# A change to a kernel

A Trainium2 kernel in raw Bass. Each change is traced through the code before it is run; then its result is given, and at the end why.

## The inputs

From the reference program:

~~~python
D_MODEL = 1024
BATCH = 1
SEQ = 512
DEPTH = 2
MIX_WIDTH = D_MODEL
ATTN_WIDTH = MIX_WIDTH // 2
POOL_WIDTH = MIX_WIDTH - ATTN_WIDTH
HEAD_DIM = 64
N_HEADS = ATTN_WIDTH // HEAD_DIM
N_KV_HEADS = 2
GROUP = N_HEADS // N_KV_HEADS
KV_WIDTH = N_KV_HEADS * HEAD_DIM
WINDOW = 128
BLOCK = 128
ROT_DIM = HEAD_DIM // 4
ROPE_THETA = 500000.0
POOL_WINDOWS = (2, 4, 8, 16)
N_POOL_GROUPS = len(POOL_WINDOWS)
POOL_GROUP_WIDTH = POOL_WIDTH // N_POOL_GROUPS
IN_WIDTH = ATTN_WIDTH + 2 * KV_WIDTH + POOL_WIDTH
D_FF = ((int(np.ceil(8 * D_MODEL / 3)) + 255) // 256) * 256
N_MOD = 6
EPS = 1e-6
NEG_INF = -1e30
DEPTH_2 = 1
HG_HEADS = 8
HG_DK = 128
HG_DV = D_MODEL // HG_HEADS
HG_DIM_K = HG_HEADS * HG_DK
HG_DIM_V = HG_HEADS * HG_DV
RET_HEADS = 4
RET_DK = 256
RET_DV = 256
RET_DIM_K = RET_HEADS * RET_DK
RET_DIM_V = RET_HEADS * RET_DV
ROPE_BASE = 10000.0
MAX_POS_OFFSET = 4096
CHUNK = 64
N_GROUPS = 4
EXPERTS_PER_GROUP = 8
N_EXPERTS = N_GROUPS * EXPERTS_PER_GROUP
def setup_inputs(seed=0):
    out = dict(first_inputs(seed))
    for name, value in second_inputs(seed + 1).items():
        if name != "x":
            out[name + "_2"] = value
    return out
def setup_inputs(seed=0):
    import zlib
    import numpy as np
    out = dict(_drawn_inputs(seed))
    spreads = {}
    factors = {'sinks': 2.987, 'b_group_2': 4.411, 'b_router_2': 2.768}
    for name, (base, spread) in spreads.items():
        noise = np.random.default_rng([zlib.crc32(name.encode()), seed]).standard_normal(out[name].shape)
        drawn = base * np.exp(spread * noise) if base else spread * noise
        out[name] = __import__('jax').numpy.asarray(drawn.astype(out[name].dtype))
    for name, factor in factors.items():
        out[name] = (out[name] * factor).astype(out[name].dtype)
    return out
~~~

## The kernel

This version passes the check below. Parts that the changes do not touch are left out, as marked.

~~~python
from contextlib import ExitStack
import concourse.bass as bass
import concourse.mybir as mybir
import numpy as np
from concourse.alu_op_type import AluOpType as ALU
F32 = mybir.dt.float32
I32 = mybir.dt.int32
F32R = mybir.dt.float32r
ACT = mybir.ActivationFunctionType
AXX = mybir.AxisListType.X
P = 128
D = 1024
KD = D // P
S = 512
T = S // P
LAYERS = 2
# ... lines 17 to 26 left out
RING = 4
# ... lines 28 to 38 left out
MOD_GROUPS = [(PRE_MIX, 0)]
# ... lines 40 to 45 left out
        for g, (_, at) in enumerate(MOD_GROUPS):
# ... lines 47 to 55 left out
RH, RDK = 4, 256
LEVELS = 7
ALPHA = 2.0 ** 0.25
RMS_EPS, LN_EPS = 1e-6, 1e-5
COL_Q, COL_F, COL_FB, COL_V, COL_G = 0, 1024, 2048, 3072, 4096
COL_RQ, COL_RK, COL_RV, COL_RG, COL_GA, COL_GB = 5120, 6144, 7168, 8192, 9216, 10240
GROUPS, PER_GROUP, EXPERTS, DE = 4, 8, 32, 512
NL = GROUPS + EXPERTS
CAP = 64
MAX_EXTRA = 16
SLOTS = 3
FIXED, WIDE = 3, 4
ORDER = [0, 1, 2, 3, 7, 8, 4, 9, 10, 5, 11, 12, 6, *range(13, EXPERTS - 1)]
BLOCKS = [(q, b) for q, p in enumerate(ORDER) for b in range(2 if FIXED <= p < FIXED + WIDE else 1)]
STATIC = len(BLOCKS)
LAST_BLOCK = {q: j for j, (q, _) in enumerate(BLOCKS)}
LOOP_SLOT = (EXPERTS - 1) % SLOTS
# ... lines 73 to 80 stand in the diff
C2 = float(np.float32(np.round((TWO_PI - C1) * 2.0**20) / 2.0**20))
C3 = float(np.float32(TWO_PI - C1 - C2))
ROUND = 1.5 * 2.0**23
def unit_freed(n):
# ... lines 85 to 92 left out
        return "mlp_lo", MLP_PIECES * l + 4 * (j + 1)
# ... lines 94 to 99 stand in the diff
    def link(self, ins):
        ins.then_inc(self.sem, 1)
        self.n += 1
        return ins
    def settle(self):
        self.eng.wait_ge(self.sem, self.n)
def shape_constants():
# ... lines 107 to 130 left out
    half = RDK // 2
    inv = 1.0 / (np.float32(10000.0) ** np.linspace(0.0, 1.0, half, dtype=np.float32))
    c["inv2"] = inv.astype(np.float32).reshape(P, 1)
    gamma = 1.0 - 2.0 ** (-5.0 - np.arange(RH, dtype=np.float64))
# ... lines 135 to 141 stand in the diff
def laid_out(inputs):
    columns = lambda a: a.reshape(LAYERS, KD, P).transpose(2, 0, 1)
    rows = lambda *parts: np.repeat(np.concatenate(parts, 1).reshape(LAYERS, 4, 512), 32, 1)
# ... lines 145 to 151 left out
def build(nc, A, K, out, stop=None):
    with ExitStack() as ctx:
        sems = {}
        def sem(name):
            if name not in sems:
                sems[name] = ctx.enter_context(nc.semaphore(name))
            return sems[name]
        arena_size = 53200
        arena_at = (nc.sbuf_base + 31) // 32 * 32
        arena = ctx.enter_context(nc.sbuf_tensor("arena", [P, arena_size], F32))
        top = [0]
        def view(memory, at, shape):
            names = "abcd"[:len(shape)]
            return memory[:, at:at + int(np.prod(shape))].rearrange(
                f"p ({' '.join(names)}) -> p {' '.join(names)}", **dict(zip(names[1:], shape[1:])))
# ... lines 167 to 172 left out
        def take(*shape):
            at = top[0]
            top[0] += int(np.prod(shape))
            assert top[0] <= arena_size, top[0]
            return view(arena, at, shape)
# ... lines 178 to 184 left out
        psum = ctx.enter_context(nc.psum_tensor("psum", [P, 8, 512], F32))
# ... lines 186 to 195 left out
        half = take(1)
        lnv, rstd = take(T), take(T)
# ... lines 198 to 257 left out
        ones = take(P)
# ... lines 259 to 296 left out
        gsig_at = top[0]
# ... lines 298 to 302 left out
        ln_g, ln_b = ln_gb[:, :, 0], ln_gb[:, :, 1]
# ... lines 304 to 307 left out
        logits = take(T, NL)
        iota = take(P)
        before = take(P)
        oh_g, gexp = take(T, GROUPS), take(T, GROUPS)
        picked = take(T, GROUPS, PER_GROUP)
# ... lines 313 to 319 stand in the diff
        steps = take(7)
        key_bias, key, place, blocks_e, wide_e, limit_e = (take(EXPERTS) for _ in range(6))
        pairs = take(EXPERTS, EXPERTS)
# ... lines 323 to 330 stand in the diff
        w2_high_at = top[0]
# ... lines 332 to 363 left out
        w13 = [[view(arena, at, (KD, DE)) for at in pair] for pair in W13_AT]
        w2s = [view(arena, at, (DE // P, D)) for at in W2_AT]
# ... lines 366 to 369 left out
        xrow = view(arena, gsig_at, (2, 512))
        ysb = view(arena, ln1_at, (2, 512))
        xsT = view(arena, ln1_at + 2 * 512, (2, KD // 2, 2 * CAP))
# ... lines 373 to 381 stand in the diff
        for n, (kind, l, j) in enumerate(UNITS):
            twice = kind == "gu" or kind == "mod" and MOD_GROUPS[l][0] == GATES
            arrivals[n % RING] += 32 if twice else 16
            loaded_at.append(arrivals[n % RING])
# ... lines 386 to 398 stand in the diff
            sp.dma_start(ccol, A["c"].rearrange("b (p k) -> p (b k)", p=P)).then_inc(sem("c_in"), 16)
            sp.dma_start(ident, K["ident"]).then_inc(sem("ident_in"), 16)
            def load(n):
                kind, l, j = UNITS[n]
                if n >= RING:
                    name, count = unit_freed(n - RING)
                    sp.wait_ge(sem(name), count)
                slot, done = ring[n % RING], ready[n % RING]
                if kind == "mod":
                    what, at = MOD_GROUPS[l]
                    w = A["ada_w"][at].rearrange("(p k) n -> p k n", p=P)[:, 2 * j:2 * j + 2]
                    dst = slot.rearrange("p (k n) -> p k n", k=2)
                    if what == GATES:
                        for a, c in enumerate((2 * D, 5 * D)):
                            sp.dma_start(dst[:, :, a * D:(a + 1) * D], w[:, :, c:c + D]).then_inc(done, 16)
# ... lines 414 to 455 left out
                hg_units(h, h % 2, ((sem("hgp_mm"), 5 * (h - 2) + 3), (sem("hgp_mm"), 5 * (h - 2) + 5)))
# ... lines 457 to 460 left out
                    waits = (sem("hgp_mm"), f + 3), (sem("hgp_mm"), f + 5)
# ... lines 462 to 485 left out
            def expert_up(e, pair, waits):
                for a, name in enumerate(("w1_2", "w3_2")):
                    sp.wait_ge(*waits[a])
                    sp.dma_start(w13[pair][a].rearrange("p (h c) n -> p h c n", h=2),
                                 A[name][0, e].rearrange("(h p c) n -> p h c n", h=2, p=P)
                                 ).then_inc(sem(f"up{pair}_loaded"), 16)
            def expert_down(e, slot, wait):
                sp.wait_ge(*wait)
                sp.dma_start(w2s[slot], A["w2_2"][0, e].rearrange("(k p) n -> p k n", p=P)
                             ).then_inc(sem(f"down{slot}_loaded"), 16)
# ... lines 496 to 500 left out
            down_first = (merged, mixed, mixed)
# ... lines 502 to 508 stand in the diff
                expert_down(e, q % SLOTS, (sem("y_mm"), freed))
# ... lines 510 to 519 stand in the diff
            if p < GU_PIECES:
# ... lines 521 to 526 left out
        def _(pool):
# ... lines 528 to 578 left out
            with nc.allow_non_contiguous_dma("small loads"):
                for dst, src in (
# ... lines 581 to 583 left out
                        (lb, A["hg_lb_logits_2"][0].rearrange("(h p) -> p h", p=P)),
                        (one_lb, A["hg_lb_logits_2"][1].rearrange("(h p) -> p h", p=P)),
# ... lines 586 to 597 stand in the diff
                    pool.wait_ge(sem("rsc_ready"), 4 * (r - 1))
                pool.dma_start(strip[:, r % 2], K["decay"][r]).then_inc(sem(f"strip{r % 2}_in"), 16)
            pool.wait_ge(sem("merge_mm"), 32)
            for dst, name in ((ln_g[:, 0], "ln1_g_2"), (ln_b[:, 0], "ln1_b_2")):
                pool.dma_start(dst, A[name][0].partition_broadcast(P)).then_inc(sem("ln0_in"), 16)
            for dst, src in ((wr[:, :, 0:GROUPS], A["w_group_2"][0].rearrange("(k p) n -> p k n", p=P)),
# ... lines 604 to 610 stand in the diff
                pool.dma_start(dst, A[name][0].partition_broadcast(P)).then_inc(sem("ln1_in"), 16)
            def ln_root(i, count):
                pool.wait_ge(sem("ln_stats"), count)
# ... lines 614 to 669 stand in the diff
# ... lines 670 to 899 left out
                features_times(what, hg_piece(b, what), slice(0, P)).then_inc(sem("hgp_mm"), 1)
# ... lines 901 to 1070 left out
            def x1_features(i):
                pe.wait_ge(sem("x1_ready"), i + 1)
# ... lines 1073 to 1075 left out
                    m = nc.tensor.transpose(psum[:, 4 + k // 4, (k % 4) * P:(k % 4 + 1) * P], x[:, i, k * P:(k + 1) * P], ident)
# ... lines 1077 to 1087 stand in the diff
                elif i == 0:
# ... lines 1089 to 1105 left out
                    x1_features(i - 1)
# ... lines 1107 to 1120 stand in the diff
                    pe.wait_ge(sem("xs_ready"), j + (1 - lag))
# ... lines 1122 to 1133 stand in the diff
                m.then_inc(sem("h_mm"), 1)
            def block_gated(j, par, lag, frees=False):
                pe.wait_ge(sem("mg_ready"), j + 1)
                if lag:
                    pe.wait_ge(sem("mgT_ready"), j + (1 - lag))
                for c in range(2):
                    m = nc.tensor.transpose(psum[:, 4 + par, c * P:(c + 1) * P], mg[:, par, c * P:(c + 1) * P], ident)
# ... lines 1141 to 1176 stand in the diff
        def _(act):
# ... lines 1178 to 1188 left out
            def pre_square(n, i):
                act.wait_ge(sem("x_ready" if n else f"x{i}_in"), T * (n - 1) + i + 1 if n else 16)
# ... lines 1191 to 1195 left out
            def to_hT(n, i):
# ... lines 1197 to 1200 left out
                for k in range(KD) if which else range(KD // 2):
# ... lines 1202 to 1204 left out
                    m = nc.scalar.activation(dst[:, i * P:(i + 1) * P], psum[:, b + k // 4, (k % 4) * P:(k % 4 + 1) * P],
                                             ACT.Identity, bias=mod_col[:, l, which, 0, k:k + 1],
                                             scale=mod_col[:, l, which, 1, k:k + 1])
# ... lines 1208 to 1322 left out
                    act.wait_ge(sem("hgp_mm"), 5 * (h - 1) + c + 1)
# ... lines 1324 to 1334 left out
                    act.wait_ge(sem("hgp_mm"), 5 * (HG - 1) + 2 * u + 2)
# ... lines 1336 to 1379 left out
                act.wait_ge(sem("hgp_mm"), 5 * h + (a + 1))
# ... lines 1381 to 1387 left out
                act.wait_ge(sem("hgp_mm"), 5 * h + 5)
# ... lines 1389 to 1530 left out
                merged_split(k)
# ... lines 1532 to 1538 stand in the diff
                    m.then_inc(sem("xT_ready"), 1) if q else C.link(m)
# ... lines 1540 to 1542 left out
            nc.scalar.activation(r4[3], r4[2], ACT.Exp).then_inc(sem("act_consts"), 1)
            def block_silu(j, par, lag):
                act.wait_ge(sem("h_mm"), j + 1)
                if lag:
                    act.wait_ge(sem("mg_ready"), j + (1 - lag))
                nc.scalar.activation(gated[:, par], psum[:, 2 + par, 0:HALF], ACT.Silu).then_inc(sem("silu_ready"), 1)
            def block_xs(j, par, lag):
                act.wait_ge(sem("xs_mm"), j + 1)
                if lag:
                    act.wait_ge(sem("h_mm"), j + (1 - lag))
                nc.scalar.activation(xsT[:, par].rearrange("p k t -> p (k t)"), bank(par), ACT.Copy
                                     ).then_inc(sem("xs_ready"), 1)
            def block_y(j, par, stored):
                act.wait_ge(sem("y_mm"), j + 1)
                if stored is not None:
                    act.wait_ge(sem(f"y{par}_stored"), stored)
                nc.scalar.activation(ysb[:, par], bank(6 + par), ACT.Copy).then_inc(sem("y_taken"), 1)
            block_xs(0, 0, 0)
            for j in range(STATIC):
# ... lines 1562 to 1578 stand in the diff
            v = nc.vector
# ... lines 1580 to 1582 left out
            v.tensor_copy(crep, csil.rearrange("p (k a) -> p k a", a=1).to_broadcast([P, KD, 32])).then_inc(sem("dve_consts"), 1)
# ... lines 1584 to 1601 left out
            def columns(g, b, at):
# ... lines 1603 to 1606 left out
                shift, scale = (mod_col[:, l, what, a].rearrange("p (j r) -> p j r", j=2) for a in range(2))
# ... lines 1608 to 2072 left out
            def norm_stats(i):
                for c in range(2):
                    C.link(v.bn_stats(bn[:, i, c], x[:, i, 512 * c:512 * c + 512]))
                C.settle()
            def layer_norm(i, n, count, done):
                v.bn_aggr(mv[:, i], bn[:, i]).then_inc(sem("ln_stats"), 1)
                dve.wait_ge(sem("ln_stats"), count)
                dve.wait_ge(sem(f"ln{n}_in"), 32)
                C.link(v.scalar_tensor_tensor(out=x[:, i], in0=x[:, i], scalar=mv[:, i, 0:1], in1=ln_g[:, n],
                                              op0=ALU.subtract, op1=ALU.mult))
                C.settle()
                dve.wait_ge(sem("ln_rstd"), count)
                v.scalar_tensor_tensor(out=x[:, i], in0=x[:, i], scalar=rstd[:, i:i + 1], in1=ln_b[:, n],
                                       op0=ALU.mult, op1=ALU.add).then_inc(done, 1)
# ... lines 2087 to 2094 left out
                layer_norm(i, 0, i + 1, sem("x1_ready"))
# ... lines 2096 to 2099 left out
            def over_tiles(a, n):
                return a.rearrange("p (a n) -> p a n", a=1).to_broadcast([P, T, n])
            def first_max(onehot, vals, vmax, n, tmp, least):
# ... lines 2103 to 2109 left out
                C.link(v.tensor_reduce(least, tmp, AXX, ALU.min))
# ... lines 2111 to 2118 stand in the diff
            gmax, least, e_diff, e_exp, e1, e2 = r4
            first_max(oh_g, lgr, gmax, GROUPS, gexp, least)
            v.tensor_tensor(gexp, lgr, last(gmax, GROUPS), ALU.subtract).then_inc(sem("dve_consts"), 1)
# ... lines 2122 to 2132 left out
            v.tensor_tensor(e_diff, e2, e1, ALU.subtract).then_inc(sem("dve_consts"), 1)
            for k in range(2):
                for i in range(T):
                    og = oh_g[:, i].rearrange("p (g a) -> p g a", a=1).to_broadcast([P, GROUPS, PER_GROUP])
# ... lines 2137 to 2143 stand in the diff
            C.link(v.tensor_scalar(e1, e_exp, 1.0, None, ALU.add))
# ... lines 2145 to 2151 left out
            C.settle()
# ... lines 2153 to 2160 stand in the diff
            C.link(v.tensor_tensor(cmp_steps, bc(cnt.rearrange("p (e a) -> p e a", a=1), EXPERTS, 7),
# ... lines 2162 to 2180 left out
# ... lines 2181 to 2186 stand in the diff
# ... lines 2187 to 2192 left out
            C.link(v.tensor_tensor(ge, ge, over_tiles(over_e, EXPERTS), ALU.mult))
# ... lines 2194 to 2208 stand in the diff
            C.link(v.tensor_scalar(table_f[:, TAB_TURNS:], ends[:, EXPERTS - 1:EXPERTS], 1.0, None, ALU.add))
# ... lines 2210 to 2218 left out
            C.link(v.tensor_reduce(at_extra, cmp_ends, AXX, ALU.add))
# ... lines 2220 to 2226 stand in the diff
                    dve.wait_ge(sem("mgT_mm"), j + (1 - lag))
                v.tensor_tensor(mg[:, par], gated[:, par], psum[:, 2 + par, HALF:2 * HALF], ALU.mult
                                ).then_inc(sem("mg_ready"), 1)
            def block_mgT(j, par, lag):
                dve.wait_ge(sem("mgT_mm"), j + 1)
                if lag:
                    dve.wait_ge(sem("y_mm"), j + (1 - lag))
                v.tensor_copy(mgT[:, par].rearrange("p c t -> p (c t)"), psum[:, 4 + par, 0:2 * P]
                              ).then_inc(sem("mgT_ready"), 1)
# ... lines 2236 to 2256 stand in the diff
    nc = _bacc.Bacc("TRN2", target_bir_lowering=False, num_devices=1)
    arrays, A, K = {}, {}, {}
    for name, a in inputs.items():
        a = np.ascontiguousarray(a)
        arrays["in_" + name] = a
        A[name] = nc.dram_tensor("in_" + name, a.shape, mybir.dt.from_np(a.dtype), kind="ExternalInput").ap()
    for name, a in {**shape_constants(), **laid_out(inputs)}.items():
        arrays["const_" + name] = a
        K[name] = nc.dram_tensor("const_" + name, a.shape, F32, kind="ExternalInput").ap()
# ... lines 2266 to 2269 left out
~~~

## The check

Each version is built for the chip and then run in the instruction-level simulator with its race detector on. The run must end, and the outputs must be finite and agree with the reference within bounds. A version can fail by a data race, a semaphore race, a deadlock, NaN or inf, wrong values, a read of memory that it has not written, or a refusal by the build. The simulator fills memory that was never written with NaN and refuses most reads of bytes that still belong to an earlier tile.

## Change 1, to the kernel above

~~~diff
--- before.py
+++ after.py
@@ -73,8 +73,7 @@
 LOOP_FREES = EXPERTS - 1 - SLOTS
 LOOP_PAR, LOOP_USES = STATIC % 2, STATIC // 2
 MAX_BLOCKS = STATIC + MAX_EXTRA
-ROW_BLOCKS = MAX_BLOCKS + 1 + (MAX_BLOCKS + 1) % 2
-Y_BLOCKS = MAX_BLOCKS + MAX_BLOCKS % 2
+ROW_BLOCKS = MAX_BLOCKS + 1
 HALF = DE // 2
 TWO_PI = 2.0 * np.pi
 C1 = 6.28125
@@ -94,6 +93,9 @@
     k0, nk = DOWN_UNITS[j]
     return "mlp_lo", MLP_PIECES * l + GU_PIECES + k0 + nk
 PIECE = 1024
+WEIGHED, SQUARED, NORMED = (1, 2, 4, 7), (3, 6, 9, 11), (5, 8, 10, 12)
+ONEHOTS, RANKS, AT, ENTRIES, X_LIST, Y_LIST, TABLE = 1, 2, 3, 4, 6, 7, 8
+MEAN, SCALED = (1, 2, 3, 5), (4, 6, 7, 8)
 class Chain:
     def __init__(self, eng, sem):
         self.eng, self.sem, self.n = eng, sem, 0
@@ -135,7 +137,8 @@
     dist = np.abs(np.arange(S + 3 * P)[None, :] - 3 * P - np.arange(P)[:, None])
     strip = gamma[:, None, None] ** dist[None] * np.where(dist == 0, 2.0, 1.0) * RDK ** -0.5
     c["iota"] = np.tile(np.arange(P, dtype=np.float32), (P, 1))
-    c["zeros"] = np.zeros((P, D), np.float32)
+    p, n = np.arange(P)[:, None], np.arange(2 * T)[None, :]
+    c["entries"] = np.concatenate([4 * S - 2 * (P * n + p), 4 * S + (p >= CAP)], 1).astype(np.float32)
     c["before"] = (np.arange(P)[:, None] < np.arange(P)[None, :]).astype(np.float32)
     c["decay"] = strip.astype(np.float32)
     return c
@@ -313,7 +316,7 @@
         es, t8 = take(T, PER_GROUP), take(T, PER_GROUP)
         oh_e = take(2, T, PER_GROUP)
         m_k = take(2, T, EXPERTS)
-        m_sum = take(T, EXPERTS)
+        m_sum = take(T + 1, EXPERTS)
         rank = take(T, EXPERTS)
         ge = take(T, EXPERTS)
         cnt, extra, ends, base_e, over_e = (take(EXPERTS) for _ in range(5))
@@ -323,8 +326,21 @@
         cmp_steps = pairs.rearrange("p a b -> p (a b)")[:, 0:EXPERTS * 7].rearrange("p (e m) -> p e m", m=7)
         cmp_ends = pairs[:, 0:MAX_EXTRA]
         r4 = [take(T) for _ in range(6)]
+        x2_sum, minus_mean, ssq2, shift2 = r4[:4]
         wts = take(2, T)
-        slot_f, slot_i = take(2, T), take(2, T)
+        slot_f, slot_at, slot_block = take(2 * T), take(2 * T), take(2 * T)
+        flat_pairs = pairs.rearrange("p a b -> p (a b)")
+        slot_k = [flat_pairs[:, T * EXPERTS * k:T * EXPERTS * (k + 1)].rearrange("p (t e) -> p t e", t=T) for k in range(2)]
+        rank_at = view(arena, gsig_at, (T, EXPERTS))
+        at_k = view(arena, gsig_at + T * EXPERTS, (2 * T, EXPERTS))
+        at_onehot = view(arena, gsig_at + 2 * 512, (2 * T, CAP))
+        block_entry = view(arena, gsig_at + 2 * 512 + 2 * T * CAP, (2 * T, ROW_BLOCKS))
+        entries = take(2 * T + 1)
+        flat_logits = logits.rearrange("p t n -> p (t n)")
+        block_starts = picked.rearrange("p t g e -> p (t g e)")[:, 0:ROW_BLOCKS]
+        entry_f, entry_over = flat_logits[:, 0:ROW_BLOCKS], flat_logits[:, ROW_BLOCKS:2 * ROW_BLOCKS]
+        x_list, y_list = before[:, 0:ROW_BLOCKS].bitcast(I32), before[:, ROW_BLOCKS:2 * ROW_BLOCKS].bitcast(I32)
+        x_now, y_now = take(1).bitcast(I32), take(1).bitcast(I32)
         TAB_LOOP, TAB_TURNS = EXPERTS - 1, EXPERTS + MAX_EXTRA
         table_f, table_i = take(TAB_TURNS + 1), take(TAB_TURNS + 1)
         align()
@@ -373,9 +389,9 @@
         gated, mg = view(arena, masks_at, (2, HALF)), view(arena, masks_at + 2 * HALF, (2, HALF))
         mgT = view(arena, rope2_at, (2, 2, P))
         yg = [[ring[k][:, i * D:(i + 1) * D] for i in range(T)] for k in range(2)]
-        x_sorted = nc.dram_tensor("x_sorted", (ROW_BLOCKS * CAP, D), F32).ap()
+        x1_rows = nc.dram_tensor("x1_rows", (2 * S, 512), F32).ap()
         x_saved = nc.dram_tensor("x_saved", (S, D), F32).ap()
-        y_dram = nc.dram_tensor("y_blocks", (Y_BLOCKS * CAP, D), F32).ap()
+        y_rows = nc.dram_tensor("y_rows", (4 * S, 512), F32).ap()
         ang2, sin_arg, cos_arg, ang2_tmp, pos2_f, pos2_i = (o_hgT[:, a] for a in range(6))
         ready = [sem(f"slot{i}_loaded") for i in range(RING)]
         arrivals, loaded_at = [0] * RING, []
@@ -386,13 +402,10 @@
         def x_done(l, which, i):
             return T * (2 * l + which) + i + 1
         def rows_of(j):
-            if not isinstance(j, int):
-                return bass.ds(j * CAP, CAP)
-            r = j
-            if j < STATIC:
-                q, b = BLOCKS[j]
-                r = ORDER[q] + min(max(ORDER[q] - FIXED, 0), WIDE) + b
-            return slice(r * CAP, (r + 1) * CAP)
+            if j >= STATIC:
+                return j
+            q, b = BLOCKS[j]
+            return ORDER[q] + min(max(ORDER[q] - FIXED, 0), WIDE) + b
         block = ctx.enter_context(nc.Block())
         @block.sync
         def _(sp):
@@ -502,7 +515,7 @@
             for e in range(FIXED):
                 expert_up(e, e, up_first[e])
                 expert_down(e, e, down_first[e])
-            sp.wait_ge(sem("table_ready"), 1)
+            sp.wait_ge(sem("routing_dve"), TABLE)
             for q in range(FIXED, EXPERTS - 1):
                 e, freed = expert_at(ORDER[q]), LAST_BLOCK[q - SLOTS] + 1
                 expert_up(e, q % SLOTS, ((sem("h_mm"), freed),) * 2)
@@ -510,10 +523,25 @@
             turns = sp.value_load(table_i[0:1, TAB_TURNS:TAB_TURNS + 1].bitcast(I32), min_val=1, max_val=MAX_EXTRA)
             with sp.Fori(0, turns) as i:
                 e = sp.value_load(table_i[0:1, bass.ds(TAB_LOOP + i, 1)].bitcast(I32), min_val=0, max_val=EXPERTS - 1)
-                expert_up(e, LOOP_SLOT, ((sem("up_free"), i + 1),) * 2)
-                expert_down(e, LOOP_SLOT, (sem("down_free"), i + 1))
+                sp.wait_ge(sem("up_free"), i + 1)
+                for h in range(2):
+                    for a, name in enumerate(("w1_2", "w3_2")):
+                        src = A[name][0, e].rearrange("(h p c) n -> p h c n", h=2, p=P)
+                        sp.dma_start(w13[LOOP_SLOT][a].rearrange("p (h c) n -> p h c n", h=2)[:, h],
+                                     src[:, h]).then_inc(sem("up_late" if h else f"up{LOOP_SLOT}_loaded"), 16)
+                sp.wait_ge(sem("down_free"), i + 1)
+                src = A["w2_2"][0, e].rearrange("(k p) n -> p k n", p=P)
+                for h in range(2):
+                    sp.dma_start(w2s[LOOP_SLOT][:, 2 * h:2 * h + 2], src[:, 2 * h:2 * h + 2]
+                                 ).then_inc(sem("down_late" if h else f"down{LOOP_SLOT}_loaded"), 16)
+            sp.wait_ge(sem(f"y{1 - LOOP_PAR}_stored"), 16 * ((STATIC + 1) // 2))
+            sp.wait_ge(sem(f"y{LOOP_PAR}_stored"), turns * 16 + 16 * LOOP_USES)
+            y_tokens = y_rows.rearrange("(t h) n -> t (h n)", h=2)
             for i in range(T):
-                sp.wait_ge(sem("x2_ready"), i + 1)
+                for k in range(2):
+                    sp.dma_start(yg[k][i], y_tokens[k * S + i * P:k * S + (i + 1) * P, :]).then_inc(sem(f"rows{i}_in"), 16)
+            for i in range(T):
+                sp.wait_ge(sem("x2_pool" if i < 2 else "x2_dve"), i % 2 + 1)
                 sp.dma_start(out[0, i * P:(i + 1) * P, :], x[:, i]).then_inc(sem("out_done"), 16)
             sp.wait_ge(sem("out_done"), 16 * T)
         def mlp_raw(l, p):
@@ -586,12 +614,6 @@
                         (hg_g, A["hg_norm_g_2"][0].rearrange("(h p) -> p h", p=P)),
                         (ret_g, A["ret_norm_g_2"][0].rearrange("(h p) -> p h", p=P))):
                     pool.dma_start(dst, src).then_inc(sem("const_in"), 16)
-            for n in range(ROW_BLOCKS * CAP // P):
-                if n % 5 == 0:
-                    pool.wait_ge(sem("hgp_mm"), n + 15)
-                pool.dma_start(x_sorted[n * P:(n + 1) * P, :], K["zeros"]).then_inc(sem("zeros_out"), 16)
-            for n in range(STATIC * CAP // P, Y_BLOCKS * CAP // P):
-                pool.dma_start(y_dram[n * P:(n + 1) * P, :], K["zeros"]).then_inc(sem("y_zeros_out"), 16)
             pool.wait_ge(sem("hg_out"), HG + 1)
             for r in range(RH):
                 if r >= 2:
@@ -604,7 +626,7 @@
                              (wr[:, :, GROUPS:NL], A["w_router_2"][0].rearrange("(k p) n -> p k n", p=P)),
                              (bias_r[:, 0:GROUPS], A["b_group_2"][0].partition_broadcast(P)),
                              (bias_r[:, GROUPS:NL], A["b_router_2"][0].partition_broadcast(P)),
-                             (iota, K["iota"]), (before, K["before"])):
+                             (iota, K["iota"]), (before, K["before"]), (entries, K["entries"])):
                 with nc.allow_non_contiguous_dma("small loads"):
                     pool.dma_start(dst, src).then_inc(sem("route_in"), 16)
             for dst, name in ((ln_g[:, 1], "ln2_g_2"), (ln_b[:, 1], "ln2_b_2")):
@@ -614,56 +636,87 @@
                 C.link(g.tensor_scalar(lnv[:, i:i + 1], mv[:, i, 1:2], 1.0, LN_EPS, ALU.mult, ALU.add))
                 C.settle()
                 g.tensor_tensor(rstd[:, i:i + 1], lnv[:, i:i + 1], half, ALU.pow).then_inc(sem("ln_rstd"), 1)
+            def keep_x1(i):
+                pool.wait_ge(sem("x1_ready"), i + 1)
+                pool.dma_start(x1_rows.rearrange("(t h) n -> t h n", h=2)[i * P:(i + 1) * P],
+                               x[:, i].rearrange("p (h n) -> p h n", h=2)).then_inc(sem("x1_kept"), 16)
             for i in range(T):
                 ln_root(i, i + 1)
-            pool.wait_ge(sem("slots_ready"), 1)
-            pool.wait_ge(sem("x1_ready"), T)
-            pool.wait_ge(sem("zeros_out"), 16 * (ROW_BLOCKS * CAP // P))
-            pool.wait_ge(sem("y_zeros_out"), 16 * (Y_BLOCKS * CAP // P - STATIC * CAP // P))
-            for i in range(T):
-                for k in range(2):
-                    pool.indirect_dma_start(
-                        out=x_sorted, out_offset=bass.IndirectOffsetOnAxis(ap=slot_i[:, k, i:i + 1].bitcast(I32), axis=0),
-                        in_=x[:, i], in_offset=None,
-                        bounds_check=ROW_BLOCKS * CAP - 1, oob_is_err=False).then_inc(sem("rows_out"), 16)
-            pool.wait_ge(sem("rows_out"), 2 * T * 16)
-            def block_rows(j, par):
-                for half in range(2):
-                    pool.dma_start(xrow[CAP * half:CAP * half + CAP, par], x_sorted[rows_of(j), 512 * half:512 * half + 512]
-                                   ).then_inc(sem(f"xrow{par}_in"), 16)
-            def store_block(j, par):
-                pool.wait_ge(sem("y_taken"), j + 1)
-                pool.sem_inc(sem("store_order"), 1)
-                for half in range(2):
-                    pool.dma_start(y_dram[rows_of(j), 512 * half:512 * half + 512], ysb[CAP * half:CAP * half + CAP, par]
-                                   ).then_inc(sem(f"y{par}_stored"), 16)
-            block_rows(0, 0)
-            block_rows(1, 1)
+                if i:
+                    keep_x1(i - 1)
+            keep_x1(T - 1)
+            pool.wait_ge(sem("routing_dve"), RANKS)
+            pool.wait_ge(sem("routing_dve"), ONEHOTS)
+            C.link(g.tensor_scalar(rank_at, rank, 1.0 / CAP, 0.5 / CAP - 0.5, ALU.mult, ALU.add))
+            C.settle()
+            C.link(g.tensor_scalar(rank_at, rank_at, ROUND, None, ALU.add))
+            C.settle()
+            C.link(g.tensor_scalar(rank_at, rank_at, ROUND, -float(CAP), ALU.subtract, ALU.mult))
+            C.settle()
+            C.link(g.tensor_tensor(rank_at, rank_at, rank, ALU.add))
+            C.settle()
+            for k in range(2):
+                g.tensor_tensor(at_k[:, T * k:T * k + T], m_k[:, k], rank_at, ALU.mult).then_inc(sem("routing_pool"), 1)
+            pool.wait_ge(sem("routing_dve"), AT)
+            for n in range(2 * T):
+                g.tensor_scalar(at_onehot[:, n], iota[:, 0:CAP], slot_at[:, n:n + 1], None, ALU.is_equal
+                                ).then_inc(sem("routing_pool"), 1)
+            def gather_rows(entry, par):
+                pool.indirect_dma_start(
+                    out=xrow[:, par], out_offset=None, in_=x1_rows,
+                    in_offset=bass.IndirectOffsetOnAxis(ap=entry, axis=0),
+                    bounds_check=2 * S - 1, oob_is_err=False).then_inc(sem(f"xrow{par}_in"), 16)
+            def scatter_rows(entry, par):
+                pool.indirect_dma_start(
+                    out=y_rows, out_offset=bass.IndirectOffsetOnAxis(ap=entry, axis=0),
+                    in_=ysb[:, par], in_offset=None,
+                    bounds_check=4 * S - 1, oob_is_err=False).then_inc(sem(f"y{par}_stored"), 16)
+            def at(entries, j):
+                return entries[:, rows_of(j):rows_of(j) + 1]
+            pool.wait_ge(sem("x1_kept"), 16 * T)
+            pool.wait_ge(sem("routing_dve"), X_LIST)
+            gather_rows(at(x_list, 0), 0)
+            gather_rows(at(x_list, 1), 1)
+            pool.wait_ge(sem("routing_dve"), Y_LIST)
             for j in range(STATIC):
                 if j + 2 <= STATIC:
                     pool.wait_ge(sem("xs_mm"), j + 1)
-                    block_rows(j + 2, j % 2)
-                store_block(j, j % 2)
-            pool.wait_ge(sem("table_ready"), 1)
+                    gather_rows(at(x_list, j + 2), j % 2)
+                pool.wait_ge(sem("y_taken"), j + 1)
+                scatter_rows(at(y_list, j), j % 2)
+            pool.wait_ge(sem("routing_dve"), TABLE)
             turns = pool.value_load(table_i[0:1, TAB_TURNS:TAB_TURNS + 1].bitcast(I32), min_val=1, max_val=MAX_EXTRA)
             with pool.Fori(0, turns) as i:
                 pool.wait_ge(sem("xs_mm"), i + (STATIC + 1))
                 pool.sem_inc(sem("store_order"), 1)
-                block_rows(i + (STATIC + 1), LOOP_PAR)
-                store_block(i + STATIC, LOOP_PAR)
-            pool.wait_ge(sem(f"y{LOOP_PAR}_stored"), turns * 32 + 32 * LOOP_USES)
+                g.tensor_copy(x_now, x_list[:, bass.ds(i + (STATIC + 1), 1)]).then_inc(sem("entry_ready"), 1)
+                pool.wait_ge(sem(f"y{LOOP_PAR}_stored"), i * 16 + 16 * LOOP_USES)
+                pool.sem_inc(sem("store_order"), 1)
+                g.tensor_copy(y_now, y_list[:, bass.ds(i + STATIC, 1)]).then_inc(sem("entry_ready"), 1)
+                pool.wait_ge(sem("entry_ready"), i * 2 + 2)
+                pool.sem_inc(sem("store_order"), 1)
+                gather_rows(x_now, LOOP_PAR)
+                pool.wait_ge(sem("y_taken"), i + (STATIC + 1))
+                pool.sem_inc(sem("store_order"), 1)
+                scatter_rows(y_now, LOOP_PAR)
+            pool.wait_ge(sem(f"xrow{LOOP_PAR}_in"), turns * 16 + 16 * (LOOP_USES + 1))
             pool.sem_inc(sem("store_order"), 1)
-            pool.wait_ge(sem(f"y{1 - LOOP_PAR}_stored"), 32 * ((STATIC + 1) // 2))
-            pool.wait_ge(sem(f"xrow{LOOP_PAR}_in"), turns * 32 + 32 * (LOOP_USES + 1))
-            pool.sem_inc(sem("store_order"), 1)
-            for i in range(T):
-                for k in range(2):
-                    pool.indirect_dma_start(
-                        out=yg[k][i], out_offset=None, in_=y_dram,
-                        in_offset=bass.IndirectOffsetOnAxis(ap=slot_i[:, k, i:i + 1].bitcast(I32), axis=0),
-                        bounds_check=Y_BLOCKS * CAP - 1, oob_is_err=False).then_inc(sem(f"rows{i}_in"), 16)
-            for i in range(T):
-                ln_root(i, T + i + 1)
+            def last_root(i):
+                pool.wait_ge(sem("tail_act"), SQUARED[i])
+                C.link(g.tensor_scalar(lnv[:, i:i + 1], ssq2[:, i:i + 1], 1.0 / D, LN_EPS, ALU.mult, ALU.add))
+                C.settle()
+                C.link(g.tensor_tensor(rstd[:, i:i + 1], lnv[:, i:i + 1], half, ALU.pow))
+                C.settle()
+                g.tensor_tensor(shift2[:, i:i + 1], minus_mean[:, i:i + 1], rstd[:, i:i + 1], ALU.mult).then_inc(sem("ln_rstd"), 1)
+            def last_bias(i):
+                pool.wait_ge(sem("tail_dve"), SCALED[i])
+                g.tensor_tensor(x[:, i], x[:, i], ln_b[:, 1], ALU.add).then_inc(sem("x2_pool"), 1)
+            last_root(0)
+            last_root(1)
+            last_bias(0)
+            last_root(2)
+            last_bias(1)
+            last_root(3)
         @block.tensor
         def _(pe):
             def need(kind, l, j):
@@ -1077,11 +1130,11 @@
                 m.then_inc(sem("xT_mm"), 1)
             def x1_logits(i):
                 if i == 0:
-                    pe.wait_ge(sem("route_in"), 96)
+                    pe.wait_ge(sem("route_in"), 112)
                 pe.wait_ge(sem("xT_ready"), T + i + 1)
                 for k in range(KD):
                     m = nc.tensor.matmul(psum[:, 6, i * NL:(i + 1) * NL], x1T[:, i % 2, k], wr[:, k], start=k == 0, stop=k == KD - 1)
-                m.then_inc(sem("logits_mm"), 1)
+                m.then_inc(sem("routing_mm"), 1)
             for i in range(T):
                 if i >= 2:
                     pe.wait_ge(sem("x_summed"), i - 1)
@@ -1107,14 +1160,21 @@
             x1_logits(T - 2)
             x1_features(T - 1)
             x1_logits(T - 1)
-            pe.wait_ge(sem("onehots_ready"), 1)
-            for i in range(T + 1):
-                o = psum[:, 7, i * EXPERTS:(i + 1) * EXPERTS]
-                for j in range(i):
-                    m = nc.tensor.matmul(o, ones, m_sum[:, j], start=j == 0, stop=j == T - 1)
-                if i < T:
-                    m = nc.tensor.matmul(o, before, m_sum[:, i], start=i == 0, stop=True)
-            m.then_inc(sem("ranks_mm"), 1)
+            pe.wait_ge(sem("routing_dve"), ONEHOTS)
+            nc.tensor.matmul(psum[:, 7, 0:(T + 1) * EXPERTS], before, m_sum.rearrange("p t e -> p (t e)"),
+                             start=True, stop=False)
+            for j in range(T):
+                later = m_sum[:, j].rearrange("p (a e) -> p a e", a=1).to_broadcast([P, T - j, EXPERTS])
+                m = nc.tensor.matmul(psum[:, 7, (j + 1) * EXPERTS:(T + 1) * EXPERTS].rearrange("p (t e) -> p t e", e=EXPERTS),
+                                     ones, later, start=False, stop=j == T - 1)
+            m.then_inc(sem("routing_mm"), 1)
+            for n in range(2 * T):
+                pe.wait_ge(sem("routing_dve"), ENTRIES + n // T)
+                pe.wait_ge(sem("routing_pool"), 2 + n + 1)
+                for half in range(2):
+                    m = nc.tensor.matmul(psum[CAP * half:CAP * half + CAP, 7, 0:ROW_BLOCKS], at_onehot[:, n], block_entry[:, n],
+                                         start=n == 0, stop=n == 2 * T - 1)
+            m.then_inc(sem("routing_mm"), 1)
             def block_features(j, par, rows, lag):
                 pe.wait_ge(sem(f"xrow{par}_in"), rows)
                 if lag:
@@ -1122,12 +1182,14 @@
                 for c in range(KD // 2):
                     m = nc.tensor.transpose(psum[:, par, c * P:(c + 1) * P], xrow[:, par, c:512:KD // 2], ident)
                 m.then_inc(sem("xs_mm"), 1)
-            def block_up(j, par, pair, loaded, lag):
+            def block_up(j, par, pair, loaded, lag, second=None):
                 pe.wait_ge(sem(f"up{pair}_loaded"), loaded)
                 pe.wait_ge(sem("xs_ready"), j + 1)
                 if lag:
                     pe.wait_ge(sem("mg_ready"), j + (1 - lag))
                 for k in range(KD):
+                    if k == KD // 2 and second is not None:
+                        pe.wait_ge(sem("up_late"), second)
                     for half in range(2):
                         m = nc.tensor.matmul(psum[CAP * half:CAP * half + CAP, 2 + par], xsT[:, par, k % 4, CAP * (k // 4):CAP * (k // 4) + CAP],
                                              w13_half(pair, k, half), start=k == 0, stop=k == KD - 1)
@@ -1141,36 +1203,38 @@
                     if c == 0 and frees:
                         m.then_inc(sem("up_free"), 1)
                 m.then_inc(sem("mgT_mm"), 1)
-            def block_down(j, par, slot, loaded, lag):
+            def block_down(j, par, slot, loaded, lag, second=None):
                 pe.wait_ge(sem(f"down{slot}_loaded"), loaded)
                 pe.wait_ge(sem("mgT_ready"), j + 1)
                 if lag:
                     pe.wait_ge(sem("y_taken"), j + (1 - lag))
                 for k in range(DE // P):
+                    if k == DE // P // 2 and second is not None:
+                        pe.wait_ge(sem("down_late"), second)
                     for half in range(2):
                         m = nc.tensor.matmul(psum[CAP * half:CAP * half + CAP, 6 + par],
                                              mgT[:, par, k % 2, CAP * (k // 2):CAP * (k // 2) + CAP],
                                              w2s[slot][:, k, 512 * half:512 * half + 512],
                                              start=k == 0, stop=k == DE // P - 1)
                 m.then_inc(sem("y_mm"), 1)
-            block_features(0, 0, 32, 0)
+            block_features(0, 0, 16, 0)
             for j, (q, _) in enumerate(BLOCKS):
                 par, lag, loads = j % 2, 2 if j >= 2 else 0, q // SLOTS + 1
                 block_up(j, par, q % SLOTS, 32 * loads, lag)
-                block_features(j + 1, 1 - par, 32 * ((j + 1) // 2 + 1), 2 if j >= 1 else 0)
+                block_features(j + 1, 1 - par, 16 * ((j + 1) // 2 + 1), 2 if j >= 1 else 0)
                 block_gated(j, par, lag, frees=j == LAST_BLOCK[LOOP_FREES])
                 block_down(j, par, q % SLOTS, 16 * loads, lag)
                 if j == LAST_BLOCK[LOOP_FREES]:
                     pe.wait_ge(sem("y_mm"), j + 1)
                     pe.sem_inc(sem("down_free"), 1)
-            pe.wait_ge(sem("table_ready"), 1)
+            pe.wait_ge(sem("routing_dve"), TABLE)
             turns = pe.value_load(table_i[0:1, TAB_TURNS:TAB_TURNS + 1].bitcast(I32), min_val=1, max_val=MAX_EXTRA)
             with pe.Fori(0, turns) as i:
                 j, loads = i + STATIC, (EXPERTS - 1) // SLOTS + 1
-                block_up(j, LOOP_PAR, LOOP_SLOT, i * 32 + 32 * loads, 1)
-                block_features(j + 1, LOOP_PAR, i * 32 + 32 * (LOOP_USES + 2), 1)
+                block_up(j, LOOP_PAR, LOOP_SLOT, i * 32 + 32 * loads, 1, second=i * 32 + 32)
+                block_features(j + 1, LOOP_PAR, i * 16 + 16 * (LOOP_USES + 2), 1)
                 block_gated(j, LOOP_PAR, 1, frees=True)
-                block_down(j, LOOP_PAR, LOOP_SLOT, i * 16 + 16 * loads, 1)
+                block_down(j, LOOP_PAR, LOOP_SLOT, i * 16 + 16 * loads, 1, second=i * 16 + 16)
                 pe.wait_ge(sem("y_mm"), i + (STATIC + 1))
                 pe.sem_inc(sem("down_free"), 1)
         @block.scalar
@@ -1532,7 +1596,7 @@
             for i in range(T):
                 act.wait_ge(sem("xT_mm"), T + i + 1)
                 if i >= 2:
-                    act.wait_ge(sem("logits_mm"), i - 1)
+                    act.wait_ge(sem("routing_mm"), i - 1)
                 for q in range(2):
                     m = nc.scalar.activation(x1T[:, i % 2, 4 * q:4 * q + 4],
                                              bank(4 + q).rearrange("p (k t) -> p k t", k=4), ACT.Copy)
@@ -1562,17 +1626,37 @@
                 par, lag = j % 2, 2 if j >= 2 else 0
                 block_silu(j, par, lag)
                 block_xs(j + 1, 1 - par, 2 if j >= 1 else 0)
-                block_y(j, par, 32 * (j // 2) if j >= 2 else None)
-            act.wait_ge(sem("table_ready"), 1)
+                block_y(j, par, 16 * (j // 2) if j >= 2 else None)
+            act.wait_ge(sem("routing_dve"), TABLE)
             turns = act.value_load(table_i[0:1, TAB_TURNS:TAB_TURNS + 1].bitcast(I32), min_val=1, max_val=MAX_EXTRA)
             with act.Fori(0, turns) as i:
                 j = i + STATIC
                 block_silu(j, LOOP_PAR, 1)
                 block_xs(j + 1, LOOP_PAR, 1)
-                block_y(j, LOOP_PAR, i * 32 + 32 * LOOP_USES)
-            for i in range(T):
+                block_y(j, LOOP_PAR, i * 16 + 16 * LOOP_USES)
+            def weigh(i):
                 act.wait_ge(sem(f"rows{i}_in"), 32)
-                nc.scalar.activation(yg[0][i], yg[0][i], ACT.Copy, scale=wts[:, 0, i:i + 1]).then_inc(sem("y_weighted"), 1)
+                nc.scalar.activation(yg[0][i], yg[0][i], ACT.Copy, scale=wts[:, 0, i:i + 1]).then_inc(sem("tail_act"), 1)
+            def last_square(i):
+                act.wait_ge(sem("tail_dve"), MEAN[i])
+                nc.scalar.activation(yg[1][i], x[:, i], ACT.Square, bias=minus_mean[:, i:i + 1],
+                                     accum_out=ssq2[:, i:i + 1]).then_inc(sem("tail_act"), 1)
+            def last_scale(i):
+                act.wait_ge(sem("ln_rstd"), T + i + 1)
+                nc.scalar.activation(x[:, i], x[:, i], ACT.Identity, scale=rstd[:, i:i + 1], bias=shift2[:, i:i + 1]
+                                     ).then_inc(sem("tail_act"), 1)
+            weigh(0)
+            weigh(1)
+            last_square(0)
+            weigh(2)
+            last_scale(0)
+            last_square(1)
+            weigh(3)
+            last_scale(1)
+            last_square(2)
+            last_scale(2)
+            last_square(3)
+            last_scale(3)
         @block.vector
         def _(dve):
             C = Chain(dve, sem("dve_order"))
@@ -2111,8 +2195,9 @@
                 C.settle()
                 C.link(v.tensor_tensor(onehot, tmp, last(least, n), ALU.is_equal))
                 C.settle()
-            dve.wait_ge(sem("route_in"), 96)
-            dve.wait_ge(sem("logits_mm"), T)
+            dve.wait_ge(sem("route_in"), 112)
+            C.link(v.memset(m_sum[:, T], 0.0))
+            dve.wait_ge(sem("routing_mm"), T)
             C.link(v.tensor_tensor(logits, psum[:, 6, 0:T * NL].rearrange("p (t n) -> p t n", t=T), over_tiles(bias_r, NL), ALU.add))
             C.settle()
             lgr, ler = logits[:, :, 0:GROUPS], logits[:, :, GROUPS:NL].rearrange("p t (g e) -> p t g e", g=GROUPS)
@@ -2137,7 +2222,7 @@
                     oe = oh_e[:, k, i].rearrange("p (a e) -> p a e", a=1).to_broadcast([P, GROUPS, PER_GROUP])
                     C.link(v.tensor_tensor(m_k[:, k, i].rearrange("p (g e) -> p g e", g=GROUPS), og, oe, ALU.mult))
             C.settle()
-            v.tensor_tensor(m_sum, m_k[:, 0], m_k[:, 1], ALU.add).then_inc(sem("onehots_ready"), 1)
+            v.tensor_tensor(m_sum[:, 0:T], m_k[:, 0], m_k[:, 1], ALU.add).then_inc(sem("routing_dve"), 1)
             dve.wait_ge(sem("act_consts"), 5)
             C.link(v.tensor_reduce(gmax, gexp, AXX, ALU.add))
             dve.wait_ge(sem("act_consts"), 6)
@@ -2153,8 +2238,9 @@
             C.link(v.scalar_tensor_tensor(out=key_bias, in0=key_bias, scalar=-2.0 ** 15, in1=iota[:, 0:EXPERTS],
                                           op0=ALU.mult, op1=ALU.subtract))
             C.link(v.tensor_scalar(steps, iota[:, 1:8], float(CAP), None, ALU.mult))
-            dve.wait_ge(sem("ranks_mm"), 1)
-            C.link(v.tensor_copy(rank, psum[:, 7, 0:T * EXPERTS].rearrange("p (t e) -> p t e", t=T)))
+            C.link(v.tensor_scalar(block_starts, iota[:, 0:ROW_BLOCKS], float(CAP), None, ALU.mult))
+            dve.wait_ge(sem("routing_mm"), T + 1)
+            v.tensor_copy(rank, psum[:, 7, 0:T * EXPERTS].rearrange("p (t e) -> p t e", t=T)).then_inc(sem("routing_dve"), 1)
             C.link(v.tensor_copy(cnt, psum[:, 7, T * EXPERTS:(T + 1) * EXPERTS]))
             C.settle()
             C.link(v.scalar_tensor_tensor(out=key, in0=cnt, scalar=float(EXPERTS), in1=key_bias, op0=ALU.mult, op1=ALU.add))
@@ -2181,6 +2267,7 @@
             C.link(v.tensor_scalar(extra, extra, 0.0, None, ALU.max))
             C.settle()
             C.link(v.tensor_tensor_scan(ends, ones[:, 0:EXPERTS], extra, 0.0, ALU.mult, ALU.add))
+            dve.wait_ge(sem("routing_dve"), RANKS)
             C.link(v.tensor_tensor(ge, rank, over_tiles(limit_e, EXPERTS), ALU.is_ge))
             C.settle()
             C.link(v.tensor_tensor(over_e, ends, extra, ALU.subtract))
@@ -2194,15 +2281,35 @@
             C.settle()
             C.link(v.tensor_tensor(ge, ge, over_tiles(base_e, EXPERTS), ALU.add))
             C.settle()
-            C.link(v.scalar_tensor_tensor(out=rank, in0=ge, scalar=float(CAP), in1=rank, op0=ALU.mult, op1=ALU.add))
+            C.link(v.scalar_tensor_tensor(out=ge, in0=ge, scalar=float(CAP), in1=rank, op0=ALU.mult, op1=ALU.add))
+            dve.wait_ge(sem("routing_pool"), 2)
+            v.tensor_reduce(slot_at, at_k, AXX, ALU.add).then_inc(sem("routing_dve"), 1)
             C.settle()
             for k in range(2):
-                C.link(v.tensor_tensor(m_k[:, k], m_k[:, k], rank, ALU.mult))
+                C.link(v.tensor_tensor(slot_k[k], m_k[:, k], ge, ALU.mult))
             C.settle()
             for k in range(2):
-                C.link(v.tensor_reduce(slot_f[:, k], m_k[:, k], AXX, ALU.add))
-            C.settle()
-            v.tensor_copy(slot_i.bitcast(I32), slot_f).then_inc(sem("slots_ready"), 1)
+                C.link(v.tensor_reduce(slot_f[:, T * k:T * k + T], slot_k[k], AXX, ALU.add))
+            C.settle()
+            def each(a, n):
+                return a.rearrange("p (t a) -> p t a", a=1).to_broadcast([P, T, n])
+            dve.wait_ge(sem("routing_dve"), AT)
+            C.link(v.tensor_tensor(slot_block, slot_f, slot_at, ALU.subtract))
+            C.settle()
+            for k in range(2):
+                n = slice(T * k, T * k + T)
+                C.link(v.tensor_tensor(block_entry[:, n], over_tiles(block_starts, ROW_BLOCKS), each(slot_block[:, n], ROW_BLOCKS),
+                                       ALU.is_equal))
+                C.settle()
+                v.tensor_tensor(block_entry[:, n], block_entry[:, n], each(entries[:, n], ROW_BLOCKS), ALU.mult
+                                ).then_inc(sem("routing_dve"), 1)
+            dve.wait_ge(sem("routing_mm"), T + 2)
+            C.link(v.tensor_scalar(entry_f, psum[:, 7, 0:ROW_BLOCKS], -1.0, entries[:, 2 * T:2 * T + 1], ALU.mult, ALU.add))
+            C.settle()
+            C.link(v.tensor_scalar(entry_over, entry_f, 2.0 * S, -2.0 * S, ALU.is_ge, ALU.mult))
+            C.settle()
+            v.tensor_tensor(x_list, entry_f, entry_over, ALU.add).then_inc(sem("routing_dve"), 1)
+            v.tensor_copy(y_list, entry_f).then_inc(sem("routing_dve"), 1)
             at_place, at_extra = table_f[:, 0:EXPERTS], table_f[:, EXPERTS:EXPERTS + MAX_EXTRA]
             C.link(v.tensor_tensor(pairs, bc(place.rearrange("p (a e) -> p a e", a=1), EXPERTS, EXPERTS),
                                    bc(iota[:, 0:EXPERTS].rearrange("p (b a) -> p b a", a=1), EXPERTS, EXPERTS), ALU.is_equal))
@@ -2220,7 +2327,7 @@
             C.settle()
             C.link(v.tensor_scalar(at_extra, at_extra, float(EXPERTS - 1), None, ALU.min))
             C.settle()
-            v.tensor_copy(table_i.bitcast(I32), table_f).then_inc(sem("table_ready"), 1)
+            v.tensor_copy(table_i.bitcast(I32), table_f).then_inc(sem("routing_dve"), 1)
             def block_mult(j, par, lag):
                 dve.wait_ge(sem("silu_ready"), j + 1)
                 if lag:
@@ -2236,21 +2343,37 @@
             for j in range(STATIC):
                 block_mult(j, j % 2, 2 if j >= 2 else 0)
                 block_mgT(j, j % 2, 2 if j >= 2 else 0)
-            dve.wait_ge(sem("table_ready"), 1)
+            dve.wait_ge(sem("routing_dve"), TABLE)
             turns = dve.value_load(table_i[0:1, TAB_TURNS:TAB_TURNS + 1].bitcast(I32), min_val=1, max_val=MAX_EXTRA)
             with dve.Fori(0, turns) as i:
                 block_mult(i + STATIC, LOOP_PAR, 1)
                 block_mgT(i + STATIC, LOOP_PAR, 1)
-            for i in range(T):
-                dve.wait_ge(sem("y_weighted"), i + 1)
+            def combine(i):
+                dve.wait_ge(sem("tail_act"), WEIGHED[i])
                 C.link(v.scalar_tensor_tensor(out=yg[0][i], in0=yg[1][i], scalar=wts[:, 1, i:i + 1], in1=yg[0][i],
                                               op0=ALU.mult, op1=ALU.add))
                 C.settle()
                 C.link(v.scalar_tensor_tensor(out=x[:, i], in0=x[:, i], scalar=ALPHA, in1=yg[0][i],
-                                              op0=ALU.mult, op1=ALU.add))
-                C.settle()
-                norm_stats(i)
-                layer_norm(i, 1, T + i + 1, sem("x2_ready"))
+                                              op0=ALU.mult, op1=ALU.add, accum_out=x2_sum[:, i:i + 1]))
+                C.settle()
+                v.tensor_scalar(minus_mean[:, i:i + 1], x2_sum[:, i:i + 1], -1.0 / D, None, ALU.mult).then_inc(sem("tail_dve"), 1)
+            def last_gain(i):
+                dve.wait_ge(sem("tail_act"), NORMED[i])
+                dve.wait_ge(sem("ln1_in"), 32)
+                v.tensor_tensor(x[:, i], x[:, i], ln_g[:, 1], ALU.mult).then_inc(sem("tail_dve"), 1)
+            def last_bias(i):
+                dve.wait_ge(sem("tail_dve"), SCALED[i])
+                v.tensor_tensor(x[:, i], x[:, i], ln_b[:, 1], ALU.add).then_inc(sem("x2_dve"), 1)
+            combine(0)
+            combine(1)
+            combine(2)
+            last_gain(0)
+            combine(3)
+            last_gain(1)
+            last_gain(2)
+            last_bias(2)
+            last_gain(3)
+            last_bias(3)
 def kernel(**inputs):
     import concourse.bacc as _bacc
     from concourse.bass_utils import run_bass_kernel_spmd as _run
~~~

### Trace

1. Hunks in order.
   - Constants: `ROW_BLOCKS` loses its rounding, `Y_BLOCKS` goes, and counter tables are added (`WEIGHED`, `ONEHOTS`..`TABLE`, `MEAN`, ...).
   - `zeros` becomes `entries` [128,9]. `m_sum` gains one tile. New views lie on `pairs`, `gsig_at`, `logits`, `picked` and `before`; `x_now`/`y_now` are new.
   - DRAM `x1_rows`, `y_rows`; `rows_of` returns a block number.
   - SP: loop weights in halves (`up_late`, `down_late`), then the final row loads and output waits.
   - Pool: no zero fill; x1 stores, rank modulo, one-hots, gather/scatter lists, new loop, tail.
   - PE: `route_in` 112, batched rank matmuls in bank 7, entry matmuls in bank 7, counts of 16, mid-chain waits.
   - ACT and DVE: list building, counts, new last norm.

2. Sizes. `ORDER` has 13+18=31 places and four are doubled, so STATIC=35, MAX_BLOCKS=51, ROW_BLOCKS=52, LOOP_PAR=1, LOOP_USES=17, LOOP_SLOT=1. Two lists of 52 need 104 columns: `before` has 128, `logits` 144. `block_starts` takes 52 of 128 in `picked`. The largest gather index is `i + (STATIC + 1)` at i=15, which is 51; the largest scatter index is 50. All fit.

3. Views at `gsig_at`: `rank_at` 0..128, `at_k` 128..384, `at_onehot` 1024..1536, `block_entry` 1536..1952. `xrow[:,0]` is 0..512. Does the first gather overwrite `at_k` too early? It waits `X_LIST`=6, and the read of `at_k` by `tensor_reduce(slot_at, ...)` gave 3. The extent of the old buffer at `gsig_at`, and `W13_AT`/`W2_AT`, are left out. The added takes are about 51 floats; the total cannot be formed.

4. Rank matmuls. The first covers columns 0:160 of bank 7 with `start=True`; with j=0 the ones matmul covers tiles 1..4, j=3 tile 4 only, all `start=False`. Tile i gets before·m_i plus the sum of ones·m_j for j<i; tile 4 starts from the zeroed `m_sum[:, T]`. The memset is linked and a `C.settle()` precedes the increment to ONEHOTS. Tiles 0..3 are never in a matmul with `stop=True`. The Trainium skill (PSUM) says last_mm acts as flag 0 and that a synchronised read of a partial sum is allowed, so the values stand.

5. DVE increments of `routing_dve`: m_sum 1, rank 2, slot_at 3, two `block_entry` halves 4 and 5, x_list 6, y_list 7, table 8. These equal the constants. `routing_pool`: at_k 1,2, one-hots 3..10; PE waits 3+n. `routing_mm`: logits 1..4, ranks 5, entries 6; DVE waits T, T+1, T+2. `route_in` has seven loads, 112.

6. Bank 7 is rewritten by the entry matmuls. DVE still reads `cnt` after RANKS=2; PE waits 4, and `C.settle()` after the `cnt` copy comes before that. Each half (partitions 0..63, 64..127) has its own `start=n == 0`, in different quadrants, so neither clears the other's bits. The next PE write to bank 7 is `block_down(1)`, behind `mgT_ready`, which DVE raises after reading `entry_f`.

7. Values. Rank 0 gives -0.492, rounded 0; 63 gives 0.492, 0; 64 gives 0.508, 1; so `rank_at` is rank mod 64. `slot_f - slot_at` is a multiple of 64 and equals one `block_starts` value. A used slot sums 2048-2·id; the entry is 2·id+h. For k=1, subtracting 1024 gives 2·token+h. An empty slot gives 2048+h for y (bound 2047) and 1024+h for x (bound 1023), so both are skipped. The integers are exact in fp32.

8. Do skipped gather rows leave NaN in `xrow`? Those bytes hold the earlier buffer at `gsig_at` and at_k values, later x1 rows; that buffer's writes are not printed. The resulting y rows are skipped in the scatter, so finite stale data never reaches the output. Each real (id, h) row is written once, and SP then reads all 2048 rows.

9. Overwrites. `before` is rewritten after the rank matmul, behind `routing_mm` T+2. `m_k` is no longer written by DVE, so Pool's read is safe; `rank` likewise, as DVE now writes `ge`. `slot_k` in `pairs` is settled before `pairs` is rebuilt.

10. Static DMA counts. Gathers 0 and 1, then j=0 issues 2 after `xs_mm` 1, and j=33 issues 35. xrow1 has had 18 gathers; features(35) waits 16·18=288. Loop i=0 features(36) waits 16·19, i=15 waits 16·34; Pool ends at turns·16+288. `y0_stored`: 18 scatters, 288 on SP. `y1_stored`: 17+turns. `block_y(2)` waits 16, and the loop waits i·16+272, all consistent.

11. Pool loop. `x_now` is rewritten after `xs_mm` i+36, which needs the previous gather landed. `y_now` is rewritten after `y1_stored` reaches i·16+272, so the previous scatter finished. Both copies are seen by `entry_ready` 2i+2 before the DMA uses them. No cycle: that gather waits for block i+35's features and for older stores only.

12. Loop weights: the first half of w1 and w3 adds 32 to `up1_loaded` (10 static loads, then 32·11), the second adds 32 to `up_late`, awaited at k=4. w2 uses 16 and `down_late` 16, awaited at k=2. `up_free`/`down_free` i+1 order the turns, so no later increment can stand in.

13. `keep_x1(i)` waits `x1_ready` i+1; the gather waits all 64 of `x1_kept`. x next changes in `combine`, far later. `yg` loads by SP follow both y store waits, which carry PE's earlier ring reads.

14. Tail. ACT counts: weigh 1,2,4,7; square 3,6,9,11; scale 5,8,10,12. DVE: combine 1,2,3,5; gain 4,6,7,8. Both match. Pool runs root0, root1, bias0 (needs 4), root2, bias1 (needs 6), root3. gain1 needs scale1, from root1; scale2 needs root2, and gain0 needs scale0. No cycle. `ln_rstd` runs T+1..T+4. The output waits are x2_pool 1,2 and x2_dve 1,2.

15. Tail values: Square(x-mean) summed over D, plus eps, pow; x·rstd-mean·rstd, gain, bias: layer norm. `last_square` writes `yg[1][i]` after `MEAN[i]`, past DVE's read. The r4 columns are idle by then. Pool's `ln_b` read is covered by DVE's `ln1_in` wait in `last_gain`.

16. No fault follows from the printed lines. The riskiest new access is the gather and scatter through lists laid over `before`; `dve.wait_ge(sem("routing_mm"), T + 2)` and the `X_LIST`/`Y_LIST` waits close it. What remains open is the unseen extent at `gsig_at` and the simulator's view of groups without stop. The forecast is a pass.

Verdict before the run: it passes the check (chance of passing: 79 in 100).

### Result

The version passed the check. It also gave the right result on a Trainium2 chip.

## Why change 1 passed

A near version failed with a semaphore race:

~~~text
SemaphoreRace: PE (I-11566) waits for semaphore $122 up1_loaded >= 352, which can be met by SP (I-980) (incremented it to 336), SP (I-981) (incremented it to 352) and also by SP (I-986) (incremented it to 368), SP (I-987) (incremented it to 384): on hardware the wait may pass after either.
~~~

From that version to this one:

~~~diff
--- before.py
+++ after.py
@@ -529,10 +529,10 @@
                         src = A[name][0, e].rearrange("(h p c) n -> p h c n", h=2, p=P)
                         sp.dma_start(w13[LOOP_SLOT][a].rearrange("p (h c) n -> p h c n", h=2)[:, h],
-                                     src[:, h]).then_inc(sem(f"up{LOOP_SLOT}_loaded"), 16)
+                                     src[:, h]).then_inc(sem("up_late" if h else f"up{LOOP_SLOT}_loaded"), 16)
                 sp.wait_ge(sem("down_free"), i + 1)
                 src = A["w2_2"][0, e].rearrange("(k p) n -> p k n", p=P)
                 for h in range(2):
                     sp.dma_start(w2s[LOOP_SLOT][:, 2 * h:2 * h + 2], src[:, 2 * h:2 * h + 2]
-                                 ).then_inc(sem(f"down{LOOP_SLOT}_loaded"), 16)
+                                 ).then_inc(sem("down_late" if h else f"down{LOOP_SLOT}_loaded"), 16)
             sp.wait_ge(sem(f"y{1 - LOOP_PAR}_stored"), 16 * ((STATIC + 1) // 2))
             sp.wait_ge(sem(f"y{LOOP_PAR}_stored"), turns * 16 + 16 * LOOP_USES)
@@ -1190,5 +1190,5 @@
                 for k in range(KD):
                     if k == KD // 2 and second is not None:
-                        pe.wait_ge(sem(f"up{pair}_loaded"), second)
+                        pe.wait_ge(sem("up_late"), second)
                     for half in range(2):
                         m = nc.tensor.matmul(psum[CAP * half:CAP * half + CAP, 2 + par], xsT[:, par, k % 4, CAP * (k // 4):CAP * (k // 4) + CAP],
@@ -1211,5 +1211,5 @@
                 for k in range(DE // P):
                     if k == DE // P // 2 and second is not None:
-                        pe.wait_ge(sem(f"down{slot}_loaded"), second)
+                        pe.wait_ge(sem("down_late"), second)
                     for half in range(2):
                         m = nc.tensor.matmul(psum[CAP * half:CAP * half + CAP, 6 + par],
@@ -1231,9 +1231,9 @@
             turns = pe.value_load(table_i[0:1, TAB_TURNS:TAB_TURNS + 1].bitcast(I32), min_val=1, max_val=MAX_EXTRA)
             with pe.Fori(0, turns) as i:
-                j, loads = i + STATIC, (EXPERTS - 1) // SLOTS
-                block_up(j, LOOP_PAR, LOOP_SLOT, i * 64 + (32 * loads + 32), 1, second=i * 64 + (32 * loads + 64))
+                j, loads = i + STATIC, (EXPERTS - 1) // SLOTS + 1
+                block_up(j, LOOP_PAR, LOOP_SLOT, i * 32 + 32 * loads, 1, second=i * 32 + 32)
                 block_features(j + 1, LOOP_PAR, i * 16 + 16 * (LOOP_USES + 2), 1)
                 block_gated(j, LOOP_PAR, 1, frees=True)
-                block_down(j, LOOP_PAR, LOOP_SLOT, i * 32 + (16 * loads + 16), 1, second=i * 32 + (16 * loads + 32))
+                block_down(j, LOOP_PAR, LOOP_SLOT, i * 16 + 16 * loads, 1, second=i * 16 + 16)
                 pe.wait_ge(sem("y_mm"), i + (STATIC + 1))
                 pe.sem_inc(sem("down_free"), 1)
~~~

The easiest place to break was the loop's weight loading, now cut into halves so that PE can start on the first. SP issues all four up-weight DMAs after one `up_free` wait, so all can be in flight together. In the near version they shared `up1_loaded`. Ten static loads leave it at 320; the first halves add up to 352, the second halves up to 384. PE waited for 352 before k=0. The message names exactly this: the first-half DMAs reach 336 and 352, the second-half ones 368 and 384, and either pair can supply the count. PE could then read a first half that had not landed.

The line that prevents it is `sem("up_late" if h else f"up{LOOP_SLOT}_loaded")`, with `pe.wait_ge(sem("up_late"), second)` at k=4. Now 352+32i on `up1_loaded` needs both first halves of that turn, and 32i+32 on `up_late` both second halves. Turn i+1's loads start only after `up_free`, raised after PE's h matmuls. `down_late` does the same for w2, which had the same shape; the message does not name it.

The rule comes from the message and the Trainium skill's DMA page: when DMAs in flight share a semaphore, an intermediate count does not say which has landed.

The trace in hindsight. The forecast was right. Step 12 decided the place where the near version broke: it put the first halves on `up1_loaded` (32·11 = 352) and the second on `up_late`, w2 likewise, with turns held apart by `up_free`/`down_free`. Its reason is brief, and step 16 ranked the lists over `before` as riskier. Recounted: 35 static blocks, 52 row blocks, 51 added floats, gather counts 16·18 and 16·34, the routing counts 1 to 8 and the tail tables all agree with the code. Steps 3, 8 and 13 rested on left-out lines: the extent at `gsig_at`, its earlier writes, and the ring and weight addresses. The pass and the chip run settle those doubts, and the one about groups without `stop`, for this run.

To carry over. When a DMA load is split so that its consumer can start on the first part, check that a wait below the full count cannot be met by the other part's increments. Parts in flight together and awaited separately need separate semaphores, and the next turn's increments must be ordered after this turn's waits or after the increments that those waits count.
